# A change to a kernel

A Trainium2 kernel in Tile for eight cores. Each change is traced through the code before it is run; then its result is given, and at the end why.

## The inputs

From the reference program:

~~~python
D_MODEL = 1024
BATCH = 1
SEQ = 512
DEPTH = 2
M_HEADS = 4
M_HEAD_DIM = D_MODEL // 8
M_WIDTH = M_HEADS * M_HEAD_DIM
M_CHUNK = 64
DA_HEADS = 4
DA_HEAD_DIM = D_MODEL // 16
DA_V_DIM = 2 * DA_HEAD_DIM
DA_QK_WIDTH = DA_HEADS * 2 * DA_HEAD_DIM
DA_WIDTH = DA_HEADS * DA_V_DIM
Q_BLOCK = 128
REL_BUCKETS = 32
REL_MAX_DIST = 128
CONV_WIDTH = 3
CONV_DIM = D_MODEL
MOE_GROUPS = 4
EXPERTS_PER_GROUP = 4
N_EXPERTS = MOE_GROUPS * EXPERTS_PER_GROUP
EXPERT_TOP_K = 2
EXPERT_FF = D_MODEL // 2
NORM_EPS = 1e-6
N_EVEN_LAYERS = (DEPTH + 1) // 2
N_ODD_LAYERS = DEPTH // 2
EVEN_SPLITS = [M_WIDTH, M_WIDTH, M_WIDTH, M_WIDTH, M_HEADS, M_HEADS, DA_QK_WIDTH, DA_QK_WIDTH, DA_WIDTH]
EVEN_IN = sum(EVEN_SPLITS)
kernel_name = "hybrid_mlstm_diffattn_shortconv_hmoe"
_drawn_inputs = setup_float32
def setup_float32(seed: int = 0) -> dict:
    key = jax.random.key(0)
    ks = iter(jax.random.split(key, 32))
    nrm = lambda shape, s: jax.random.normal(next(ks), shape, jnp.float32) * s
    D = D_MODEL
    fg_base = jnp.linspace(3.0, 6.0, M_HEADS, dtype=jnp.float32)
    return {
        "x": nrm((BATCH, SEQ, D), 1.0),
        "rel_bias": nrm((REL_BUCKETS, DA_HEADS), 0.5),
        "norm_mix": 1.0 + nrm((DEPTH, D), 0.02),
        "norm_ffn": 1.0 + nrm((DEPTH, D), 0.02),
        "norm_final": 1.0 + nrm((D,), 0.02),
        "w_in_even": nrm((N_EVEN_LAYERS, D, EVEN_IN), D ** -0.5),
        "w_out_even": nrm((N_EVEN_LAYERS, M_WIDTH + DA_WIDTH, D), (M_WIDTH + DA_WIDTH) ** -0.5),
        "m_igate_b": nrm((N_EVEN_LAYERS, M_HEADS), 0.1),
        "m_fgate_b": fg_base[None, :] + nrm((N_EVEN_LAYERS, M_HEADS), 0.1),
        "m_head_norm": 1.0 + nrm((N_EVEN_LAYERS, M_WIDTH), 0.02),
        "lam_q1": nrm((N_EVEN_LAYERS, DA_HEAD_DIM), 0.1),
        "lam_k1": nrm((N_EVEN_LAYERS, DA_HEAD_DIM), 0.1),
        "lam_q2": nrm((N_EVEN_LAYERS, DA_HEAD_DIM), 0.1),
        "lam_k2": nrm((N_EVEN_LAYERS, DA_HEAD_DIM), 0.1),
        "da_subln": 1.0 + nrm((N_EVEN_LAYERS, DA_V_DIM), 0.02),
        "w_in_odd": nrm((N_ODD_LAYERS, D, 3 * CONV_DIM), D ** -0.5),
        "conv_w": nrm((N_ODD_LAYERS, CONV_WIDTH, CONV_DIM), CONV_WIDTH ** -0.5),
        "w_out_odd": nrm((N_ODD_LAYERS, CONV_DIM, D), CONV_DIM ** -0.5),
        "router_group_w": nrm((DEPTH, D, MOE_GROUPS), D ** -0.5),
        "router_group_b": nrm((DEPTH, MOE_GROUPS), 0.01),
        "router_expert_w": nrm((DEPTH, D, N_EXPERTS), D ** -0.5),
        "router_expert_b": nrm((DEPTH, N_EXPERTS), 0.01),
        "exp_w_gate": nrm((DEPTH, N_EXPERTS, D, EXPERT_FF), D ** -0.5),
        "exp_w_up": nrm((DEPTH, N_EXPERTS, D, EXPERT_FF), D ** -0.5),
        "exp_w_down": nrm((DEPTH, N_EXPERTS, EXPERT_FF, D), EXPERT_FF ** -0.5),
    }
def setup_float32(seed=0):
    import zlib
    import numpy as np
    out = dict(_drawn_inputs(seed))
    spreads = {}
    factors = {'norm_final': 23.765,
     'm_igate_b': 64.0,
     'm_head_norm': 15.016,
     'lam_q1': 6.454,
     'router_group_b': 14.236,
     'router_expert_b': 42.384,
     'lam_q2': 2.754,
     'da_subln': 4.356,
     'norm_ffn': 4.067}
    for name, (base, spread) in spreads.items():
        noise = np.random.default_rng([zlib.crc32(name.encode()), seed]).standard_normal(out[name].shape)
        drawn = base * np.exp(spread * noise) if base else spread * noise
        out[name] = __import__('jax').numpy.asarray(drawn.astype(out[name].dtype))
    for name, factor in factors.items():
        out[name] = (out[name] * factor).astype(out[name].dtype)
    return out
def setup_inputs():
    return {k: jnp.asarray(v).astype(jnp.bfloat16) for k, v in setup_float32(0).items()}
~~~

## The kernel

This version passes the check below. Parts that the changes do not touch are left out, as marked.

~~~python
import math
import ml_dtypes
import numpy as np
import concourse.bass as bass
from concourse import mybir
BF = mybir.dt.bfloat16
F32 = mybir.dt.float32
OP = mybir.AluOpType
AF = mybir.ActivationFunctionType
AX = mybir.AxisListType
GROUPS = [list(range(8))]
ALL8 = ("core_a", "core_b", "hbm")
EPS = 1e-6
LAM_INIT = 0.8 - 0.6 * math.exp(0.0)
BIG = 1e30
GSC = 2.0 ** 60
CAP = 104
def input_shard_spec():
    return {
        "exp_w_gate": (None, ALL8, None, None),
        "exp_w_up": (None, ALL8, None, None),
        "exp_w_down": (None, ALL8, None, None),
    }
def _bucket(n):
    n = np.maximum(n, 0)
    nf = np.maximum(n, 1).astype(np.float32)
    large = 16 + (np.log(nf / np.float32(16)) / np.float32(math.log(8.0)) * np.float32(16)).astype(np.int32)
    return np.where(n < 16, n, np.minimum(large, 31))
# ... lines 29 to 58 left out
def kernel(tc, ins, outs):
    nc = tc.nc
    V, S, T, G, Y = nc.vector, nc.scalar, nc.tensor, nc.gpsimd, nc.sync
# ... lines 62 to 77 left out
    rv_d = nc.dram_tensor("rvec_scratch", [1, 384], F32)
# ... lines 79 to 85 left out
    cst, wts, wep, act, psp = [p.__enter__() for p in pools]
    def ps(shape=(128, 512), dtype=F32, name="ps"):
        return psp.tile(list(shape), dtype, name=name, tag="ps")
    def sb(shape, dtype, name, pool=None, tag=None):
        return (pool or act).tile(list(shape), dtype, name=name, tag=tag or name)
    def warm(n, w=512):
        pw_ = ps(name="warm")
        for _ in range(n):
            tc.keep_in_program_order(T.matmul(pw_[:, 0:w], lhsT=zb[:, 0:128], rhs=zb[:, 0:w], start=True, stop=True))
# ... lines 95 to 100 left out
    def rsqrt(o, i):
        G.tensor_tensor(out=o, in0=i, in1=nhalf[:, 0:o.shape[1]], op=OP.pow)
# ... lines 103 to 134 left out
    def C(name):
        o, n = cfo[name]
        return cf[:, o:o + n]
    def B(name):
        o, n = cbo[name]
        return cb[:, o:o + n]
# ... lines 141 to 146 left out
    for n_, nm in enumerate(("lam_q1", "lam_k1", "lam_q2", "lam_k2")):
# ... lines 148 to 163 left out
    we, wep2 = {}, {}
    XK = {"g": ("exp_w_gate", 8), "u": ("exp_w_up", 8), "d": ("exp_w_down", 4)}
    def load_experts(l, which, gate=None):
        for e, nm in which:
            key, kk = XK[nm]
            if (l, nm) not in wep2:
                wep2[l, nm] = sb([128, 2, kk, 4096 // kk], BF, f"we{l}{nm}", wep, tag="we")
            t_ = wep2[l, nm][:, e]
            if gate is not None:
                V.tensor_copy(t_[:, 0, 0:1], gate)
            Y.dma_start(out=t_, in_=ins[key][l, e].rearrange("(k p) c -> p k c", p=128))
            we[l, e, nm] = t_
# ... lines 176 to 207 left out
        V.tensor_tensor_reduce(out=junk[0][:], in0=xt[:, i, :], in1=xt[:, i, :], scale=1.0, scalar=0.0,
                               op0=OP.mult, op1=OP.add, accum_out=ss4[:, i:i + 1])
# ... lines 210 to 212 left out
        V.scalar_tensor_tensor(out=xhl[:, k, 1, :], in0=p_, scalar=vec[:, k:k + 1],
                               in1=xhl[:, k, 0, :], op0=OP.mult, op1=OP.subtract)
# ... lines 215 to 217 left out
    V.tensor_scalar(out=ms4[:], in0=ss4[:], scalar1=1.0 / 1024, scalar2=EPS, op0=OP.mult, op1=OP.add)
# ... lines 219 to 226 left out
    def qk(k, which):
        for hl in range(2):
            T.matmul(pqk[which][:], lhsT=(wq, wk)[which][:, k, :], rhs=xhl[:, k, hl, :], start=(k == 0 and hl == 0),
                     stop=(k == 7 and hl == 1))
# ... lines 231 to 250 left out
    V.tensor_tensor(out=qT[:], in0=pqk[0][:], in1=rsb[:], op=OP.mult)
    kT = sb([128, 512], F32, "kT", mxp)
    V.tensor_tensor(out=kT[:], in0=pqk[1][:], in1=rsb[:], op=OP.mult)
    snd = sb([128, 8, 64], F32, "snd", mxp)
    def send_transposed(att, i0, n):
        pT = ps(name="pT")
        for i in range(i0, i0 + n):
            T.transpose(pT[:, (i - i0) * 128:(i - i0 + 1) * 128], att[:, i, :], C("ident"))
        S.activation(out=snd[:, 2 * i0:2 * (i0 + n), :].rearrange("p s t -> p (s t)"), in_=pT[:, 0:n * 128], func=AF.Copy)
# ... lines 260 to 264 left out
    def out_gates(h0):
        po_ = ps(name="pog")
        for h_ in (h0, h0 + 1):
            for k in range(8):
                for hl in range(2):
                    T.matmul(po_[:, (h_ - h0) * 64:(h_ - h0 + 1) * 64], lhsT=wog[:, k, h_ * 128:(h_ + 1) * 128],
                             rhs=xow[:, k, hl, :], start=(k == 0 and hl == 0), stop=(k == 7 and hl == 1))
        return po_
    def out_gates_evac(h0, po_):
        V.tensor_tensor(out=og[:, h0:h0 + 2], in0=po_[:, 0:128].rearrange("p (h t) -> p h t", h=2),
                        in1=rso_[:].unsqueeze(1).to_broadcast([128, 2, 64]), op=OP.mult)
    cmp = tc.If(pid < 4)
    with cmp as cond:
# ... lines 278 to 290 left out
        V.tensor_tensor(out=gt[:], in0=pgt_[:, 0:8].rearrange("p (i g) -> p i g", g=2),
                        in1=rs4[:].unsqueeze(2).to_broadcast([128, 4, 2]), op=OP.mult)
        def vx_tile(i):
            pvx = ps(name="pvx")
            for k in range(8):
                for hl in range(2):
                    T.matmul(pvx[:, 0:128], lhsT=xhl[:, k, hl, i * 128:(i + 1) * 128], rhs=wv[:, k, :],
                             start=(k == 0 and hl == 0), stop=(k == 7 and hl == 1))
            S.activation(out=vx[:, i, 0:128], in_=pvx[:, 0:128], func=AF.Copy, scale=rs4[:, i:i + 1])
        fg = sb([128, 4], F32, "m_fg", ap_)
        V.tensor_scalar(out=fg[:], in0=gt[:, :, 1], scalar1=small[:, 1:2], scalar2=None, op0=OP.add)
        af = sb([128, 4], F32, "m_af", ap_)
        V.scalar_tensor_tensor(out=af[:], in0=fg[:], scalar=-1.0, in1=fg[:], op0=OP.mult, op1=OP.min)
# ... lines 304 to 311 left out
        V.tensor_scalar(out=ig[:], in0=gt[:, :, 0], scalar1=small[:, 0:1], scalar2=None, op0=OP.add)
        lf = sb([128, 4], F32, "m_lf", ap_)
        V.scalar_tensor_tensor(out=lf[:], in0=fg[:], scalar=0.0, in1=lnf[:], op0=OP.min, op1=OP.subtract)
        pSs = []
        def scores(j):
            pS = ps(name="pS")
            n = 512 - 128 * j
            T.matmul(pS[:, 0:n], lhsT=kT[:, j * 128:(j + 1) * 128], rhs=qT[:, j * 128:512], start=True, stop=True)
            pSs.append(pS)
# ... lines 321 to 329 left out
        V.tensor_tensor(out=a_[:], in0=ig[:], in1=Fc[:], op=OP.subtract)
# ... lines 331 to 335 left out
        M = sb([128, 512], F32, "m_M", ap_)
        V.tensor_tensor_scan(out=M[:], data0=pA[:], data1=zz[:], initial=0.0, op0=OP.max, op1=OP.max)
# ... lines 338 to 345 left out
        V.tensor_tensor(out=mm[:], in0=pM[:, 0:4], in1=Fc[:], op=OP.add)
# ... lines 347 to 350 left out
        V.tensor_tensor(out=Md[:], in0=M[:].rearrange("p (i t) -> p i t", i=4),
                        in1=C("mask").unsqueeze(1).to_broadcast([128, 4, 128]), op=OP.add)
        W = {}
        for j in range(4):
            n = 512 - 128 * j
            E = sb([128, n], F32, f"m_E{j}", ap_)
# ... lines 357 to 395 left out
    with cond.Else():
# ... lines 397 to 399 left out
        def vd_tile(i):
            pvx = ps(name="pvx")
            for k in range(8):
                for hl in range(2):
                    T.matmul(pvx[:, 0:128], lhsT=xhl[:, k, hl, i * 128:(i + 1) * 128], rhs=wv[:, k, :],
                             start=(k == 0 and hl == 0), stop=(k == 7 and hl == 1))
            S.activation(out=vd[:, i, :], in_=pvx[:, 0:128], func=AF.Copy, scale=rs4[:, i:i + 1])
# ... lines 407 to 414 left out
        V.scalar_tensor_tensor(out=lam[:], in0=le[:, 0:1], scalar=LAM_INIT, in1=le[:, 1:2], op0=OP.add, op1=OP.subtract)
        nlam = sb([128, 1], F32, "d_nlam", ap_)
        V.tensor_scalar(out=nlam[:], in0=lam[:], scalar1=-1.0, scalar2=None, op0=OP.mult)
        sub2 = sb([128, 128], F32, "d_sub2", ap_)
        G.tensor_scalar(out=sub2[:], in0=sub[:], scalar1=1.0 - LAM_INIT, scalar2=None, op0=OP.mult)
        st_ = {}
        def d_scores(qt):
            nk = (qt + 1) * 128
            st_[qt] = {"pS": []}
            for i2 in range(2):
                pS = ps(name="pS")
                T.matmul(pS[:, 0:nk], lhsT=qT[64 * i2:64 * i2 + 64, qt * 128:(qt + 1) * 128],
                         rhs=kT[64 * i2:64 * i2 + 64, 0:nk], start=True, stop=True)
                st_[qt]["pS"].append(pS)
        d_scores(3)
        BB = sb([128, 512], F32, "d_BB", ap_)
        c31 = sb([128, 1], F32, "d_c31", ap_)
        V.tensor_scalar(out=c31[:], in0=rb31[:, bass.ds(head, 1)], scalar1=8.0, scalar2=None, op0=OP.mult)
        V.memset(BB[:, 0:256], 0.0)
        V.tensor_scalar(out=BB[:, 0:256], in0=BB[:, 0:256], scalar1=c31[:], scalar2=None, op0=OP.add)
# ... lines 435 to 438 left out
        def d_soft(qt):
# ... lines 440 to 456 left out
            A = sb([128, nk], F32, f"d_A{qt}", ap_)
# ... lines 458 to 461 left out
        def d_trans(qt):
            nk = (qt + 1) * 128
            pT = ps(name="pAT")
            for j in range(qt + 1):
                T.transpose(pT[:, j * 128:(j + 1) * 128], st_[qt]["A"][:, j * 128:(j + 1) * 128], C("ident"))
            AT = sb([128, nk], F32, f"d_AT{qt}", ap_)
            S.activation(out=AT[:], in_=pT[:, 0:nk], func=AF.Copy)
            st_[qt]["AT"] = AT
        def d_out(qt):
            pO = ps(name="pO")
            for j in range(qt + 1):
                T.matmul(pO[:, 0:128], lhsT=st_[qt]["AT"][:, j * 128:(j + 1) * 128], rhs=vd[:, j, :], start=(j == 0), stop=(j == qt))
            jk = sb([128, 128], F32, f"d_jk{qt}", ap_)
            so = sb([128, 1], F32, f"d_so{qt}", ap_)
            S.activation(out=jk[:], in_=pO[:, 0:128], func=AF.Square, scale=128.0 ** -0.5, accum_out=so[:])
            mo_ = sb([128, 1], F32, f"d_mo{qt}", ap_)
            V.scalar_tensor_tensor(out=mo_[:], in0=st_[qt]["e2"][:], scalar=EPS, in1=so[:], op0=OP.mult, op1=OP.add)
            rso = sb([128, 1], F32, f"d_rso{qt}", ap_)
            rsqrt(rso[:], mo_[:])
            V.scalar_tensor_tensor(out=att[:, qt, :], in0=pO[:, 0:128], scalar=rso[:], in1=sub2[:], op0=OP.mult, op1=OP.mult)
# ... lines 482 to 504 left out
    def allgather(dst, src, pat="R p f -> S p R f"):
        with tc.collective(replica_groups=GROUPS, shared_outs=[dst], sems=1) as cc:
            inc = cc.remote_dma_broadcast_einops(dst, src, remote_sem=cc.sems[0], repeat=pat)
            cc.wait_inc(cc.sems[0], inc, acquire=[dst])
    def alltoall(dst, src):
        with tc.collective(replica_groups=GROUPS, shared_outs=[dst], sems=1) as cc:
            inc = cc.remote_dma_broadcast_einops(dst, src, remote_sem=cc.sems[0], rearrange="R p S f -> S p R f")
            cc.wait_inc(cc.sems[0], inc, acquire=[dst])
# ... lines 513 to 522 left out
        V.tensor_scalar(out=r1[:], in0=pp[:, 0:1], scalar1=1.0 / 1024, scalar2=EPS, op0=OP.mult, op1=OP.add)
# ... lines 524 to 526 left out
    def out_proj(lhs, wo, order=tuple(range(8))):
        po = ps(name="po")
        for n_, k in enumerate(order):
            for hl in range(2):
                for j in range(2):
                    T.matmul(po[64 * j:64 * j + 64, :], lhsT=lhs(k, hl), rhs=wo[:, k, j * 512:(j + 1) * 512],
                             start=(n_ == 0 and hl == 0), stop=(n_ == 7 and hl == 1))
        return po
# ... lines 535 to 548 left out
        hg2 = sb([128, 4], F32, "hg2", mxp)
        V.tensor_scalar(out=hg2[:], in0=vec[:, 56:60], scalar1=0.5, scalar2=None, op0=OP.mult)
        V.scalar_tensor_tensor(out=og[:], in0=og[:], scalar=1.0, in1=hg2[:].unsqueeze(2).to_broadcast([128, 4, 64]),
                               op0=OP.add, op1=OP.mult)
# ... lines 553 to 556 left out
    V.tensor_tensor(out=rcv[:, 0:4, :], in0=rcv[:, 0:4, :], in1=og[:], op=OP.mult)
    V.tensor_tensor(out=rhl[:, 1, 4:8, :], in0=rcv[:, 4:8, :], in1=rhl[:, 0, 4:8, :], op=OP.subtract)
    S.activation(out=rhl[:, 0, 0:4, :], in_=rcv[:, 0:4, :], func=AF.Copy)
    V.tensor_tensor(out=rhl[:, 1, 0:4, :], in0=rcv[:, 0:4, :], in1=rhl[:, 0, 0:4, :], op=OP.subtract)
# ... lines 561 to 563 left out
    bp = bp_cm.__enter__()
    pools.append(bp_cm)
    x1 = sb([128, 512], F32, "x1")
    V.tensor_tensor(out=x1[:], in0=po[:], in1=xres[:], op=OP.add)
    def moe(l, xx, nhl, after_cal=None, on_chunk=None):
        L = f"_{l}"
        hall = sb([128, nhl, 8, 512], BF, "hall" + L, tag="hall")
        cal = sb([128, 8, 2], F32, "cal" + L)
        sel = sb([128, 8, 2], BF, "sel" + L)
        with tc.collective(replica_groups=GROUPS, shared_outs=[hall[:], sel[:], cal[:]], sems=nhl + 2) as cc:
            warm(5)
            hs = sb([128, nhl, 512], BF, "hs" + L, tag="hs")
            sqx = sb([128, 512], F32, "njunk" + L, tag="njunk")
            s1x = sb([128, 1], F32, "nssx" + L)
# ... lines 578 to 581 left out
            V.tensor_scalar(out=hs[:, 0, :], in0=hf0[:], scalar1=rs[:], scalar2=None, op0=OP.mult)
            i0 = cc.remote_dma_broadcast_einops(hall[:, 0], hs[:, 0, :], remote_sem=cc.sems[0], repeat="R p f -> S p R f")
            pxt = ps(name="pxt")
            for k2 in range(4):
# ... lines 586 to 597 left out
            gm = sb([128, 1], F32, "gm" + L)
            V.tensor_reduce(out=gm[:], in_=lg[:, 0:4], axis=AX.X, op=OP.max)
            em_ = sb([128, 16], F32, "elm" + L)
            V.scalar_tensor_tensor(out=em_[:].rearrange("p (g e) -> p g e", g=4),
                                   in0=lg[:, 0:4].unsqueeze(2).to_broadcast([128, 4, 4]), scalar=gm[:],
                                   in1=lg[:, 4:20].rearrange("p (g e) -> p g e", g=4), op0=OP.subtract, op1=OP.add)
            t8 = sb([128, 8], F32, "t8" + L)
            V.max(t8[:], em_[:])
            sls = sb([128, 16], BF, "sls" + L)
            V.tensor_scalar(out=sls[:], in0=em_[:], scalar1=t8[:, 1:2], scalar2=None, op0=OP.is_ge)
            i1 = cc.remote_dma_broadcast_einops(sel[:], sls[:].rearrange("p (s e) -> p s e", s=8), remote_sem=cc.sems[1],
                                                rearrange="R p S f -> S p R f")
            if nhl == 2:
                V.scalar_tensor_tensor(out=hs[:, 1, :], in0=hf0[:], scalar=rs[:], in1=hs[:, 0, :], op0=OP.mult,
                                       op1=OP.subtract)
                i2 = cc.remote_dma_broadcast_einops(hall[:, 1], hs[:, 1, :], remote_sem=cc.sems[2], repeat="R p f -> S p R f")
            ed = sb([128, 16], F32, "ed" + L)
            V.tensor_scalar(out=ed[:], in0=em_[:], scalar1=t8[:, 0:1], scalar2=None, op0=OP.subtract)
            ee = sb([128, 16], F32, "ee" + L)
            S.activation(out=ee[:], in_=ed[:], func=AF.Exp)
            gd = sb([128, 4], F32, "gd" + L)
            V.tensor_scalar(out=gd[:], in0=lg[:, 0:4], scalar1=gm[:], scalar2=None, op0=OP.subtract)
            ge = sb([128, 4], F32, "ge" + L)
            gs = sb([128, 1], F32, "gs" + L)
# ... lines 622 to 635 left out
            warm(8)
            ovf = sb([128, 8, 512], BF, "ovf" + L, tag="ovf", pool=bp)
            tc.keep_in_program_order(G.memset(ovf[:], 0.0))
            cc.wait_inc(cc.sems[1], i1, acquire=[sel[:]])
            pp = ps(name="ppos")
            T.matmul(pp[:, 0:16], lhsT=B("tri"), rhs=sel[:].rearrange("p r e -> p (r e)"), start=True, stop=False)
            for r in range(7):
                T.matmul(pp[:, 2 * (r + 1):16].rearrange("p (r e) -> p r e", e=2), lhsT=B("on"),
# ... lines 644 to 647 left out
            P = sb([128, 8, 2, CAP], BF, "P" + L, tag="P", pool=bp)
            for re_ in range(16):
                V.tensor_scalar(out=P[:, re_ // 2, re_ % 2, :], in0=B("iota")[:, 0:CAP], scalar1=pos[:, re_:re_ + 1], scalar2=None,
                                op0=OP.is_equal)
            sr = sb([128, 2], BF, "sr" + L)
            with nc.allow_low_precision(reason="counts up to 8 are exact"):
                V.tensor_reduce(out=sr[:], in_=sel[:].rearrange("p r e -> p e r"), axis=AX.X, op=OP.add)
            pcn = ps(name="pcn")
            T.matmul(pcn[:, 0:2], lhsT=B("on"), rhs=sr[:], start=True, stop=True)
            cnm = sb([128, 1], F32, "cnm" + L)
            V.tensor_reduce(out=cnm[:], in_=pcn[:, 0:2], axis=AX.X, op=OP.max)
            cnr = sb([128, 4], F32, "cnr" + L)
            for i in range(4):
                V.tensor_scalar(out=cnr[:, i:i + 1], in0=cnm[:], scalar1=float(CAP + 128 * i), scalar2=None, op0=OP.is_gt)
            cnf = sb([128, 1], F32, "cnf" + L)
            V.tensor_reduce(out=cnf[:], in_=cnr[:], axis=AX.X, op=OP.add)
            cni = sb([128, 1], mybir.dt.int32, "cni" + L)
            V.tensor_copy(cni[:], cnf[:])
            c3 = sb([128, 8, 2, 3], BF, "c3" + L)
            cr1 = sb([128, 8, 2], F32, "cr1" + L)
            cc.wait_inc(cc.sems[0], i0, acquire=[hall[:, 0]])
            if nhl == 2:
                cc.wait_inc(cc.sems[2], i2, acquire=[hall[:, 1]])
            cc.wait_inc(cc.sems[-1], i3, acquire=[cal[:]])
        G.tensor_copy(c3[:, :, :, 0], cal[:])
        G.tensor_tensor(out=cr1[:], in0=cal[:], in1=c3[:, :, :, 0], op=OP.subtract)
        G.tensor_copy(c3[:, :, :, 1], cr1[:])
        G.tensor_tensor(out=c3[:, :, :, 2], in0=cr1[:], in1=c3[:, :, :, 1], op=OP.subtract)
        if after_cal:
            after_cal(cal[:, 0, 0:1])
        N2 = 2 * CAP
        hg = sb([128, 8, nhl, N2], BF, "hg" + L, tag="hg", pool=bp)
        F4 = 4 * CAP
        tgs = [sb([128, 512], F32, f"tg{e}" + L, tag=f"tg{e}", pool=bp) for e in range(2)]
        sgs = [sb([128, 512], F32, f"sg{e}" + L, tag=f"sg{e}", pool=bp) for e in range(2)]
        aab = [sb([128, 1024], BF, f"aa{e}" + L, tag=f"aa{e}", pool=bp) for e in range(2)]
        aas = [a_[:, 0:nhl * F4].rearrange("p (h f) -> p h f", h=nhl) for a_ in aab]
        ytb = [sb([128, nhl, 2, 512], BF, f"yt{e}" + L, tag=f"yt{e}", pool=bp) for e in range(2)]
        ys = [y_[0:CAP] for y_ in ytb]
        PTb = sb([128, 8, 2, 64], BF, "PT" + L, tag="PT", pool=bp)
        PT = PTb[0:CAP]
        def overflow():
            rounds = nc.values_load(cni[0:1, 0:1], min_val=0, max_val=4)
            with tc.If(rounds > 0):
                posd = sb([128, 2, 8], F32, "posd")
                V.tensor_scalar(out=posd[:], in0=pos[:].rearrange("p (r e) -> p e r", e=2), scalar1=float(CAP), scalar2=None,
                                op0=OP.subtract)
                calT = sb([128, 2, 8], F32, "calT")
                V.tensor_scalar(out=calT[:], in0=cal[:].rearrange("p r e -> p e r"), scalar1=0.25, scalar2=None, op0=OP.mult)
                pos2, cal2 = sb([128, 8], F32, "pos2"), sb([128, 8], F32, "cal2")
                w2 = sb([128, 2], F32, "w2")
                P2 = aab[1][:].rearrange("p (r s) -> p r s", r=8)
                hg2 = ytb[0][:].rearrange("p h j (k s) -> p h j k s", k=4)
                aa2 = aab[0][:, 0:nhl * 512].rearrange("p (h f) -> p h f", h=nhl)
                y2 = ytb[1][:].rearrange("p h j c -> p h (j c)")
                st1 = sgs[0][:].bitcast(BF).rearrange("p (r c) -> p r c", r=8)
                st2 = sgs[1][:].bitcast(BF).rearrange("p (r c) -> p r c", r=8)
                st3 = tgs[1][:].bitcast(BF)
                tg, sg, wac = tgs[0][:, 0:128], tgs[0][:, 128:256], tgs[0][:, 256:384]
                P2s, PT2 = PTb[:, 0:1].rearrange("p r e t -> p (r e t)"), PTb[:, 1, 0, :]
                with tc.For_i(0, rounds):
                    with tc.For_i(0, 2) as ei:
                        V.tensor_copy(pos2[:], posd[:, bass.ds(ei, 1), :].squeeze(1))
                        V.tensor_copy(cal2[:], calT[:, bass.ds(ei, 1), :].squeeze(1))
                        for r in range(8):
                            V.tensor_scalar(out=P2[:, r, :], in0=B("iota"), scalar1=pos2[:, r:r + 1], scalar2=None,
                                            op0=OP.is_equal)
                        V.tensor_scalar(out=wac, in0=P2[:, 0, :], scalar1=cal2[:, 0:1], scalar2=None, op0=OP.mult)
                        for r in range(1, 8):
                            V.scalar_tensor_tensor(out=wac, in0=P2[:, r, :], scalar=cal2[:, r:r + 1], in1=wac, op0=OP.mult,
                                                   op1=OP.add)
                        pw = ps(name="pw2")
                        T.matmul(pw[:, 0:1], lhsT=wac, rhs=C("ones")[:, 0:1], start=True, stop=True)
                        V.tensor_copy(w2[:, 0:1], pw[:, 0:1])
                        with tc.For_i(0, nhl) as hi:
                            with tc.For_i(0, 4) as ki:
                                V.tensor_copy(st1, hall[:, bass.ds(hi, 1), :, bass.ds(ki * 128, 128)].squeeze(1))
                                for j in range(2):
                                    pg = ps(name="pg2")
                                    for r in range(8):
                                        T.matmul(pg[:, 0:128], lhsT=st1[64 * j:64 * j + 64, r, :],
                                                 rhs=P2[64 * j:64 * j + 64, r, :], start=(r == 0), stop=(r == 7))
                                    V.tensor_copy(hg2[:, bass.ds(hi, 1), j, bass.ds(ki, 1), :].squeeze(1).squeeze(1), pg[:, 0:128])
                        with tc.For_i(0, 4) as mi:
                            pp_ = {}
                            for nm, st_ in (("g", st1), ("u", st2)):
                                wt = wep2[l, nm][:].rearrange("p e k c -> p (e k) c")
                                V.tensor_copy(st_, wt[:, bass.ds(ei * 8, 8), bass.ds(mi * 128, 128)])
                                pp_[nm] = ps(name="pgu2")
                                for k in range(8):
                                    for hl in range(nhl):
                                        T.matmul(pp_[nm][:, 0:128], lhsT=st_[:, k, :], rhs=hg2[:, hl, k // 4, k % 4, :],
                                                 start=(k == 0 and hl == 0), stop=(k == 7 and hl == nhl - 1))
                            S.activation(out=tg, in_=pp_["g"][:, 0:128], func=AF.Tanh, scale=0.5)
                            V.scalar_tensor_tensor(out=sg, in0=tg, scalar=1.0, in1=pp_["g"][:, 0:128], op0=OP.add, op1=OP.mult)
                            V.tensor_tensor(out=sg, in0=sg, in1=pp_["u"][:, 0:128], op=OP.mult)
                            V.tensor_copy(st3[:, 0:128], sg)
                            V.tensor_copy(aa2[:, 0, bass.ds(mi * 128, 128)], st3[:, 0:128])
                            if nhl == 2:
                                V.tensor_tensor(out=aa2[:, 1, bass.ds(mi * 128, 128)], in0=sg, in1=st3[:, 0:128], op=OP.subtract)
                        with tc.For_i(0, 4) as ji:
                            wt = wep2[l, "d"][:].rearrange("p e m c -> p (e m) c")
                            sd = st1.rearrange("p r c -> p (r c)").rearrange("p (m c) -> p m c", m=4)
                            V.tensor_copy(sd, wt[:, bass.ds(ei * 4, 4), bass.ds(ji * 256, 256)])
                            py = ps(name="py2")
                            for mt in range(4):
                                for hl in range(nhl):
                                    T.matmul(py[:, 0:256], lhsT=aa2[:, hl, mt * 128:(mt + 1) * 128], rhs=sd[:, mt, :],
                                             start=(mt == 0 and hl == 0), stop=(mt == 3 and hl == nhl - 1))
                            V.tensor_scalar(out=st3[:, 0:256], in0=py[:, 0:256], scalar1=w2[:, 0:1], scalar2=None, op0=OP.mult)
                            V.tensor_copy(y2[:, 0, bass.ds(ji * 256, 256)], st3[:, 0:256])
                            if nhl == 2:
                                V.scalar_tensor_tensor(out=y2[:, 1, bass.ds(ji * 256, 256)], in0=py[:, 0:256], scalar=w2[:, 0:1],
                                                       in1=st3[:, 0:256], op0=OP.mult, op1=OP.subtract)
                        with tc.For_i(0, 8) as ri:
                            V.tensor_copy(P2s, P2[:, bass.ds(ri, 1), :].squeeze(1))
                            pt_ = ps([128, 1024], BF, "ptp2")
                            T.transpose(pt_[:, 0:128], P2s, B("ident"))
                            V.tensor_copy(PT2, pt_[:, 0:64])
                            pc = ps(name="pc2")
                            for hl in range(nhl):
                                for j in range(2):
                                    T.matmul(pc[64 * j:64 * j + 64, :], lhsT=PT2, rhs=y2[:, hl, j * 512:(j + 1) * 512],
                                             start=(hl == 0), stop=(hl == nhl - 1))
                            V.tensor_copy(sgs[1][:], ovf[:, bass.ds(ri, 1), :].squeeze(1))
                            V.tensor_tensor(out=ovf[:, bass.ds(ri, 1), :].squeeze(1), in0=pc[:], in1=sgs[1][:], op=OP.add)
                    V.tensor_scalar(out=posd[:], in0=posd[:], scalar1=-128.0, scalar2=None, op0=OP.add)
        for hl in range(nhl):
            for m_ in range(2):
                pg = [[ps(name="pg"), ps(name="pg")] for j in range(2)]
                for r in range(8):
                    for k2 in range(2):
                        for j in range(2):
                            c0 = (2 * m_ + k2) * 128
                            T.matmul(pg[j][k2][:, 0:N2], lhsT=hall[64 * j:64 * j + 64, hl, r, c0:c0 + 128],
                                     rhs=P[64 * j:64 * j + 64, r].rearrange("p e s -> p (e s)"),
                                     start=(r == 0), stop=(r == 7))
                if hl == 0 and m_ == 0:
                    overflow()
                for k2 in range(2):
                    for j in range(2):
                        o_ = hg[:, 4 * j + 2 * m_ + k2, hl, :]
                        if j == 0:
                            S.activation(out=o_, in_=pg[j][k2][:, 0:N2], func=AF.Copy)
                        else:
                            V.tensor_copy(o_, pg[j][k2][:, 0:N2])
        def gu(e, nm):
            p_ = ps(name="p" + nm)
            for mt in range(4):
                for k in range(8):
                    for hl in range(nhl):
                        T.matmul(p_[:, mt * CAP:(mt + 1) * CAP], lhsT=we[l, e, nm][:, k, mt * 128:(mt + 1) * 128],
                                 rhs=hg[:, k, hl, e * CAP:(e + 1) * CAP], start=(k == 0 and hl == 0),
                                 stop=(k == 7 and hl == nhl - 1))
            return p_
        for e in range(2):
            pgt, put = gu(e, "g"), gu(e, "u")
            tg, sg, aa = tgs[e][:, 0:F4], sgs[e][:, 0:F4], aas[e]
            S.activation(out=tg, in_=pgt[:, 0:F4], func=AF.Tanh, scale=0.5)
            V.scalar_tensor_tensor(out=sg, in0=tg, scalar=1.0, in1=pgt[:, 0:F4], op0=OP.add, op1=OP.mult)
            if nhl == 2:
                V.tensor_tensor(out=tg, in0=sg, in1=put[:, 0:F4], op=OP.mult)
                S.activation(out=aa[:, 0, :], in_=tg, func=AF.Copy)
                V.tensor_tensor(out=aa[:, 1, :], in0=tg, in1=aa[:, 0, :], op=OP.subtract)
            else:
                V.tensor_tensor(out=aa[:, 0, :], in0=sg, in1=put[:, 0:F4], op=OP.mult)
            if e == 0:
                pw = ps(name="pw")
                for e2 in range(2):
                    for r in range(8):
                        T.matmul(pw[0:CAP, 3 * e2:3 * e2 + 3], lhsT=P[:, r, e2, :], rhs=c3[:, r, e2, :], start=(r == 0),
                                 stop=(r == 7))
                wsl = sb([CAP, 2], F32, "wsl" + L)
                V.tensor_reduce(out=wsl[:], in_=pw[0:CAP, 0:6].rearrange("p (e c) -> p e c", c=3), axis=AX.X, op=OP.add)
                wsl2 = sb([CAP, 2], F32, "wsl2" + L)
                V.tensor_scalar(out=wsl2[:], in0=wsl[:], scalar1=0.25, scalar2=None, op0=OP.mult)
                for hf_ in range(2):
                    pt_ = ps([128, 1024], BF, "ptp")
                    for r in range(4):
                        for e2 in range(2):
                            c0 = (r * 2 + e2) * 128
                            T.transpose(pt_[0:CAP, c0:c0 + 128], P[:, hf_ * 4 + r, e2, :], B("ident"))
                    V.tensor_copy(PT[:, hf_ * 4:hf_ * 4 + 4].rearrange("p r e t -> p (r e) t"),
                                  pt_[0:CAP, :].rearrange("p (q d t) -> p q d t", d=2, t=64)[:, :, 0, :])
        ch = ((0, 256), (256, 128), (384, 128))
        nq = len(ch)
        cdt = F32 if nhl == 2 else BF
        cs_ = sb([128, 8 * 512], cdt, "cs" + L, tag="hall")
        cr = sb([128, 8 * 512], cdt, "cr" + L, wts, tag="wo")
        csq = [cs_[:, 8 * c0:8 * (c0 + w)].rearrange("p (r c) -> p r c", r=8) for c0, w in ch]
        crq = [cr[:, 8 * c0:8 * (c0 + w)].rearrange("p (r c) -> p r c", r=8) for c0, w in ch]
        xo = sb([128, 512], F32, "xmoe" + L)
        def down(e, q):
            c0, w = ch[q]
            py = ps(name="py")
            for mt in range(4):
                wd = we[l, e, "d"][:, mt, :].rearrange("p (j c) -> p j c", j=2)[:, :, c0:c0 + w]
                for hl in range(nhl):
                    T.matmul(py[0:CAP, 0:2 * w].rearrange("p (j c) -> p j c", j=2), lhsT=aas[e][:, hl, mt * CAP:(mt + 1) * CAP],
                             rhs=wd, start=(mt == 0 and hl == 0), stop=(mt == 3 and hl == nhl - 1))
            y_ = ys[e][:, :, :, c0:c0 + w]
            p3 = py[0:CAP, 0:2 * w].rearrange("p (j c) -> p j c", j=2)
            S.activation(out=y_[:, 0], in_=p3, func=AF.Copy, scale=wsl2[:, e:e + 1])
            if nhl == 2:
                V.scalar_tensor_tensor(out=y_[:, 1], in0=p3, scalar=wsl2[:, e:e + 1], in1=y_[:, 0],
                                       op0=OP.mult, op1=OP.subtract)
        parts = []
        with tc.collective(replica_groups=GROUPS, shared_outs=[cr[:]], sems=nq) as cc:
            inc = []
            def combine(q):
                c0, w = ch[q]
                rn_ = 512 // w
                for rp in range(8 // rn_):
                    pc = ps(name="pc")
                    for rr in range(rn_):
                        r = rp * rn_ + rr
                        for e in range(2):
                            for hl in range(nhl):
                                for j in range(2):
                                    T.matmul(pc[64 * j:64 * j + 64, rr * w:(rr + 1) * w], lhsT=PT[:, r, e, :],
                                             rhs=ys[e][:, hl, j, c0:c0 + w],
                                             start=(e == 0 and hl == 0), stop=(e == 1 and hl == nhl - 1))
                    rs_ = slice(rn_ * rp, rn_ * (rp + 1))
                    V.tensor_tensor(out=csq[q][:, rs_, :], in0=pc[:].rearrange("p (r c) -> p r c", r=rn_),
                                         in1=ovf[:, rs_, c0:c0 + w], op=OP.add)
                inc.append(cc.remote_dma_broadcast_einops(crq[q], csq[q], remote_sem=cc.sems[q],
                                                          rearrange="R p S f -> S p R f"))
# ... lines 875 to 916 left out
    def load_wi(gate):
        load_experts(0, ((0, "d"), (1, "d")), gate)
        V.tensor_copy(wi_o[:, 0, 0:3072:1024], gate.to_broadcast([128, 3]))
        for c3 in (1, 2, 0):
            Y.dma_start(out=wi_o[:, :, c3 * 1024:(c3 + 1) * 1024],
                        in_=ins["w_in_odd"][0, :, c3 * 1024:(c3 + 1) * 1024].rearrange("(k p) c -> p k c", p=128))
        load_experts(1, ((0, "g"),))
# ... lines 924 to 929 left out
        V.tensor_tensor(out=xg[:, c0:c0 + w], in0=x2[:, c0:c0 + w], in1=gmx[:, c0:c0 + w], op=OP.mult)
# ... lines 931 to 937 left out
        V.tensor_tensor(out=hv[1], in0=p4, in1=hv[0], op=OP.subtract)
# ... lines 939 to 943 left out
    def conv_mm(ks, hls):
        for hl in hls:
            for k2 in ks:
                for k in (k2, 4 + k2):
                    for c3 in (1, 2):
                        for j in range(2):
                            T.matmul(pcu[c3][64 * j:64 * j + 64, :], lhsT=hc[:, hl, k, :],
                                     rhs=wi_o[:, k, c3 * 1024 + j * 512:c3 * 1024 + (j + 1) * 512],
                                     start=(k == 0 and hl == 0), stop=(k == 7 and hl == 1))
# ... lines 953 to 960 left out
    V.scalar_tensor_tensor(out=z[:], in0=pcu[2][:], scalar=rs[:], in1=cg[:], op0=OP.mult, op1=OP.mult)
    pbg = ps(name="pbg")
    def bg(cts):
        for ct in cts:
            for k in range(8):
                for hl in range(2):
                    T.matmul(pbg[:, ct * 64:(ct + 1) * 64], lhsT=wi_o[:, k, ct * 128:(ct + 1) * 128], rhs=hc[:, hl, k, :],
                             start=(k == 0 and hl == 0), stop=(k == 7 and hl == 1))
# ... lines 969 to 997 left out
    V.tensor_tensor(out=zm[:], in0=zall[:], in1=selp[:].unsqueeze(2).to_broadcast([128, 8, 16]), op=OP.mult)
    V.tensor_reduce(out=zh[:], in_=zm[:].rearrange("p r (k t) -> p k t r", t=2), axis=AX.X, op=OP.add)
    hz = sb([128, 8, 2], F32, "hz", bp)
    V.tensor_tensor(out=hz[:], in0=zh[:], in1=cw[0].unsqueeze(2).to_broadcast([128, 8, 2]), op=OP.mult)
# ... lines 1002 to 1004 left out
    V.tensor_tensor(out=zc[:, :, 0:2], in0=zc[:, :, 0:2], in1=hz[:], op=OP.add)
    V.tensor_tensor(out=zc[:, :, 0], in0=zc[:, :, 0], in1=h1[:], op=OP.add)
# ... lines 1007 to 1009 left out
        V.tensor_tensor(out=vf[:, ks], in0=pbg[:, 256 * h_:256 * h_ + 256].rearrange("p (k t) -> p k t", k=4),
                        in1=zc[:, ks], op=OP.mult)
        S.activation(out=vc[:, 0, ks], in_=vf[:, ks], func=AF.Copy)
        V.tensor_tensor(out=vc[:, 1, ks], in0=vf[:, ks], in1=vc[:, 0, ks], op=OP.subtract)
# ... lines 1014 to 1016 left out
    V.scalar_tensor_tensor(out=x3[:], in0=po[:], scalar=rs[:], in1=x2[:], op0=OP.mult, op1=OP.add)
# ... lines 1018 to 1036 left out
~~~

## The check

Each version is built for the chip and then run in the instruction-level simulator with its race detector on. The run must end, and the outputs must be finite and agree with the reference within bounds. A version can fail by a data race, a semaphore race, a deadlock, NaN or inf, wrong values, a read of memory that it has not written, or a refusal by the build. The simulator fills memory that was never written with NaN and refuses most reads of bytes that still belong to an earlier tile. Tile gives a tile its slot at its first write; tiles of one tag take their slots in the order in which the code first writes them, while other ready work may be reordered; a deadlock over slots is found when the kernel is built.

## Change 1, to the kernel above

~~~diff
--- before.py
+++ after.py
@@ -654,15 +654,8 @@
                 V.tensor_reduce(out=sr[:], in_=sel[:].rearrange("p r e -> p e r"), axis=AX.X, op=OP.add)
             pcn = ps(name="pcn")
             T.matmul(pcn[:, 0:2], lhsT=B("on"), rhs=sr[:], start=True, stop=True)
-            cnm = sb([128, 1], F32, "cnm" + L)
-            V.tensor_reduce(out=cnm[:], in_=pcn[:, 0:2], axis=AX.X, op=OP.max)
-            cnr = sb([128, 4], F32, "cnr" + L)
-            for i in range(4):
-                V.tensor_scalar(out=cnr[:, i:i + 1], in0=cnm[:], scalar1=float(CAP + 128 * i), scalar2=None, op0=OP.is_gt)
-            cnf = sb([128, 1], F32, "cnf" + L)
-            V.tensor_reduce(out=cnf[:], in_=cnr[:], axis=AX.X, op=OP.add)
             cni = sb([128, 1], mybir.dt.int32, "cni" + L)
-            V.tensor_copy(cni[:], cnf[:])
+            V.tensor_reduce(out=cni[:], in_=pcn[:, 0:2], axis=AX.X, op=OP.max)
             c3 = sb([128, 8, 2, 3], BF, "c3" + L)
             cr1 = sb([128, 8, 2], F32, "cr1" + L)
             cc.wait_inc(cc.sems[0], i0, acquire=[hall[:, 0]])
@@ -676,19 +669,29 @@
         if after_cal:
             after_cal(cal[:, 0, 0:1])
         N2 = 2 * CAP
-        hg = sb([128, 8, nhl, N2], BF, "hg" + L, tag="hg", pool=bp)
+        hgb = sb([128, 32 * CAP], BF, "hg" + L, tag="hg", pool=bp)
+        hg = hgb[:, 0:16 * nhl * CAP].rearrange("p (k h s) -> p k h s", k=8, h=nhl)
+        ovp = (0, 0, 4) if l == 0 else (0, 0, 4)
         F4 = 4 * CAP
         tgs = [sb([128, 512], F32, f"tg{e}" + L, tag=f"tg{e}", pool=bp) for e in range(2)]
         sgs = [sb([128, 512], F32, f"sg{e}" + L, tag=f"sg{e}", pool=bp) for e in range(2)]
         aab = [sb([128, 1024], BF, f"aa{e}" + L, tag=f"aa{e}", pool=bp) for e in range(2)]
         aas = [a_[:, 0:nhl * F4].rearrange("p (h f) -> p h f", h=nhl) for a_ in aab]
-        ytb = [sb([128, nhl, 2, 512], BF, f"yt{e}" + L, tag=f"yt{e}", pool=bp) for e in range(2)]
-        ys = [y_[0:CAP] for y_ in ytb]
+        ytb = [sb([128, 2048], BF, f"yt{e}" + L, tag=f"yt{e}", pool=bp) for e in range(2)]
+        ys = [y_[0:CAP, 0:nhl * 1024].rearrange("p (h j c) -> p h j c", h=nhl, j=2) for y_ in ytb]
         PTb = sb([128, 8, 2, 64], BF, "PT" + L, tag="PT", pool=bp)
         PT = PTb[0:CAP]
         def overflow():
-            rounds = nc.values_load(cni[0:1, 0:1], min_val=0, max_val=4)
-            with tc.If(rounds > 0):
+            cnt = nc.values_load(cni[0:1, 0:1], min_val=0, max_val=512)
+            with tc.If(cnt > CAP):
+                cnr = sb([128, 5], F32, "cnr")
+                V.tensor_copy(cnr[:, 4:5], cni[:])
+                for i in range(4):
+                    V.tensor_scalar(out=cnr[:, i:i + 1], in0=cnr[:, 4:5], scalar1=float(CAP + 128 * i), scalar2=None, op0=OP.is_gt)
+                cnf = sb([128, 1], F32, "cnf")
+                V.tensor_reduce(out=cnf[:], in_=cnr[:, 0:4], axis=AX.X, op=OP.add)
+                rni = sb([128, 1], mybir.dt.int32, "rni")
+                V.tensor_copy(rni[:], cnf[:])
                 posd = sb([128, 2, 8], F32, "posd")
                 V.tensor_scalar(out=posd[:], in0=pos[:].rearrange("p (r e) -> p e r", e=2), scalar1=float(CAP), scalar2=None,
                                 op0=OP.subtract)
@@ -696,15 +699,16 @@
                 V.tensor_scalar(out=calT[:], in0=cal[:].rearrange("p r e -> p e r"), scalar1=0.25, scalar2=None, op0=OP.mult)
                 pos2, cal2 = sb([128, 8], F32, "pos2"), sb([128, 8], F32, "cal2")
                 w2 = sb([128, 2], F32, "w2")
-                P2 = aab[1][:].rearrange("p (r s) -> p r s", r=8)
-                hg2 = ytb[0][:].rearrange("p h j (k s) -> p h j k s", k=4)
-                aa2 = aab[0][:, 0:nhl * 512].rearrange("p (h f) -> p h f", h=nhl)
-                y2 = ytb[1][:].rearrange("p h j c -> p h (j c)")
-                st1 = sgs[0][:].bitcast(BF).rearrange("p (r c) -> p r c", r=8)
-                st2 = sgs[1][:].bitcast(BF).rearrange("p (r c) -> p r c", r=8)
-                st3 = tgs[1][:].bitcast(BF)
+                P2 = ytb[1][:].bitcast(F32).rearrange("p (r s) -> p r s", r=8)
+                hg2 = ytb[0][:].bitcast(F32).rearrange("p (j k s) -> p j k s", j=2, k=4)
+                y2 = ytb[0][:].bitcast(F32)
+                aa2 = tgs[1]
+                st = hgb[:, 0:2048].bitcast(F32)
+                st8 = st.rearrange("p (r c) -> p r c", r=8)
+                st4 = st.rearrange("p (m c) -> p m c", m=4)
                 tg, sg, wac = tgs[0][:, 0:128], tgs[0][:, 128:256], tgs[0][:, 256:384]
-                P2s, PT2 = PTb[:, 0:1].rearrange("p r e t -> p (r e t)"), PTb[:, 1, 0, :]
+                P2s, PT2 = PTb[:, 0:1].rearrange("p r e t -> p (r e t)"), tgs[0][:, 384:448]
+                rounds = nc.values_load(rni[0:1, 0:1], min_val=1, max_val=4)
                 with tc.For_i(0, rounds):
                     with tc.For_i(0, 2) as ei:
                         V.tensor_copy(pos2[:], posd[:, bass.ds(ei, 1), :].squeeze(1))
@@ -719,71 +723,63 @@
                         pw = ps(name="pw2")
                         T.matmul(pw[:, 0:1], lhsT=wac, rhs=C("ones")[:, 0:1], start=True, stop=True)
                         V.tensor_copy(w2[:, 0:1], pw[:, 0:1])
-                        with tc.For_i(0, nhl) as hi:
-                            with tc.For_i(0, 4) as ki:
-                                V.tensor_copy(st1, hall[:, bass.ds(hi, 1), :, bass.ds(ki * 128, 128)].squeeze(1))
-                                for j in range(2):
-                                    pg = ps(name="pg2")
-                                    for r in range(8):
-                                        T.matmul(pg[:, 0:128], lhsT=st1[64 * j:64 * j + 64, r, :],
-                                                 rhs=P2[64 * j:64 * j + 64, r, :], start=(r == 0), stop=(r == 7))
-                                    V.tensor_copy(hg2[:, bass.ds(hi, 1), j, bass.ds(ki, 1), :].squeeze(1).squeeze(1), pg[:, 0:128])
+                        with tc.For_i(0, 4) as ki:
+                            if nhl == 2:
+                                V.tensor_tensor(out=st8, in0=hall[:, 0, :, bass.ds(ki * 128, 128)],
+                                                in1=hall[:, 1, :, bass.ds(ki * 128, 128)], op=OP.add)
+                            else:
+                                V.tensor_copy(st8, hall[:, 0, :, bass.ds(ki * 128, 128)])
+                            for j in range(2):
+                                pg = ps(name="pg2")
+                                for r in range(8):
+                                    T.matmul(pg[:, 0:128], lhsT=st8[64 * j:64 * j + 64, r, :],
+                                             rhs=P2[64 * j:64 * j + 64, r, :], start=(r == 0), stop=(r == 7))
+                                V.tensor_copy(hg2[:, j, bass.ds(ki, 1), :].squeeze(1), pg[:, 0:128])
                         with tc.For_i(0, 4) as mi:
                             pp_ = {}
-                            for nm, st_ in (("g", st1), ("u", st2)):
+                            for nm in ("g", "u"):
                                 wt = wep2[l, nm][:].rearrange("p e k c -> p (e k) c")
-                                V.tensor_copy(st_, wt[:, bass.ds(ei * 8, 8), bass.ds(mi * 128, 128)])
+                                V.tensor_copy(st8, wt[:, bass.ds(ei * 8, 8), bass.ds(mi * 128, 128)])
                                 pp_[nm] = ps(name="pgu2")
                                 for k in range(8):
-                                    for hl in range(nhl):
-                                        T.matmul(pp_[nm][:, 0:128], lhsT=st_[:, k, :], rhs=hg2[:, hl, k // 4, k % 4, :],
-                                                 start=(k == 0 and hl == 0), stop=(k == 7 and hl == nhl - 1))
+                                    T.matmul(pp_[nm][:, 0:128], lhsT=st8[:, k, :], rhs=hg2[:, k // 4, k % 4, :],
+                                             start=(k == 0), stop=(k == 7))
                             S.activation(out=tg, in_=pp_["g"][:, 0:128], func=AF.Tanh, scale=0.5)
                             V.scalar_tensor_tensor(out=sg, in0=tg, scalar=1.0, in1=pp_["g"][:, 0:128], op0=OP.add, op1=OP.mult)
-                            V.tensor_tensor(out=sg, in0=sg, in1=pp_["u"][:, 0:128], op=OP.mult)
-                            V.tensor_copy(st3[:, 0:128], sg)
-                            V.tensor_copy(aa2[:, 0, bass.ds(mi * 128, 128)], st3[:, 0:128])
-                            if nhl == 2:
-                                V.tensor_tensor(out=aa2[:, 1, bass.ds(mi * 128, 128)], in0=sg, in1=st3[:, 0:128], op=OP.subtract)
+                            V.tensor_tensor(out=aa2[:, bass.ds(mi * 128, 128)], in0=sg, in1=pp_["u"][:, 0:128], op=OP.mult)
                         with tc.For_i(0, 4) as ji:
                             wt = wep2[l, "d"][:].rearrange("p e m c -> p (e m) c")
-                            sd = st1.rearrange("p r c -> p (r c)").rearrange("p (m c) -> p m c", m=4)
-                            V.tensor_copy(sd, wt[:, bass.ds(ei * 4, 4), bass.ds(ji * 256, 256)])
+                            V.tensor_copy(st4, wt[:, bass.ds(ei * 4, 4), bass.ds(ji * 256, 256)])
                             py = ps(name="py2")
                             for mt in range(4):
-                                for hl in range(nhl):
-                                    T.matmul(py[:, 0:256], lhsT=aa2[:, hl, mt * 128:(mt + 1) * 128], rhs=sd[:, mt, :],
-                                             start=(mt == 0 and hl == 0), stop=(mt == 3 and hl == nhl - 1))
-                            V.tensor_scalar(out=st3[:, 0:256], in0=py[:, 0:256], scalar1=w2[:, 0:1], scalar2=None, op0=OP.mult)
-                            V.tensor_copy(y2[:, 0, bass.ds(ji * 256, 256)], st3[:, 0:256])
-                            if nhl == 2:
-                                V.scalar_tensor_tensor(out=y2[:, 1, bass.ds(ji * 256, 256)], in0=py[:, 0:256], scalar=w2[:, 0:1],
-                                                       in1=st3[:, 0:256], op0=OP.mult, op1=OP.subtract)
+                                T.matmul(py[:, 0:256], lhsT=aa2[:, mt * 128:(mt + 1) * 128], rhs=st4[:, mt, :],
+                                         start=(mt == 0), stop=(mt == 3))
+                            V.tensor_scalar(out=y2[:, bass.ds(ji * 256, 256)], in0=py[:, 0:256], scalar1=w2[:, 0:1], scalar2=None,
+                                            op0=OP.mult)
                         with tc.For_i(0, 8) as ri:
                             V.tensor_copy(P2s, P2[:, bass.ds(ri, 1), :].squeeze(1))
                             pt_ = ps([128, 1024], BF, "ptp2")
                             T.transpose(pt_[:, 0:128], P2s, B("ident"))
                             V.tensor_copy(PT2, pt_[:, 0:64])
                             pc = ps(name="pc2")
-                            for hl in range(nhl):
-                                for j in range(2):
-                                    T.matmul(pc[64 * j:64 * j + 64, :], lhsT=PT2, rhs=y2[:, hl, j * 512:(j + 1) * 512],
-                                             start=(hl == 0), stop=(hl == nhl - 1))
-                            V.tensor_copy(sgs[1][:], ovf[:, bass.ds(ri, 1), :].squeeze(1))
-                            V.tensor_tensor(out=ovf[:, bass.ds(ri, 1), :].squeeze(1), in0=pc[:], in1=sgs[1][:], op=OP.add)
+                            for j in range(2):
+                                T.matmul(pc[64 * j:64 * j + 64, :], lhsT=PT2, rhs=y2[:, j * 512:(j + 1) * 512],
+                                         start=True, stop=True)
+                            V.tensor_copy(st[:, 0:512], ovf[:, bass.ds(ri, 1), :].squeeze(1))
+                            V.tensor_tensor(out=ovf[:, bass.ds(ri, 1), :].squeeze(1), in0=pc[:], in1=st[:, 0:512], op=OP.add)
                     V.tensor_scalar(out=posd[:], in0=posd[:], scalar1=-128.0, scalar2=None, op0=OP.add)
         for hl in range(nhl):
             for m_ in range(2):
                 pg = [[ps(name="pg"), ps(name="pg")] for j in range(2)]
                 for r in range(8):
+                    if (hl, m_, r) == ovp:
+                        overflow()
                     for k2 in range(2):
                         for j in range(2):
                             c0 = (2 * m_ + k2) * 128
                             T.matmul(pg[j][k2][:, 0:N2], lhsT=hall[64 * j:64 * j + 64, hl, r, c0:c0 + 128],
                                      rhs=P[64 * j:64 * j + 64, r].rearrange("p e s -> p (e s)"),
                                      start=(r == 0), stop=(r == 7))
-                if hl == 0 and m_ == 0:
-                    overflow()
                 for k2 in range(2):
                     for j in range(2):
                         o_ = hg[:, 4 * j + 2 * m_ + k2, hl, :]
~~~

### Trace

**1. Hunks in order.**
- Count: the `cnm`/`cnr`/`cnf` chain is removed; `cni` (int32) is written directly by `V.tensor_reduce` from `pcn[:, 0:2]` in PSUM.
- Buffers: `hg` becomes a view of flat `hgb` (tag `hg`, 3328 bf16); `ytb` becomes flat `[128, 2048]`; `ys` is a view.
- Overflow head: `cnt` is loaded, with `tc.If(cnt > CAP)`; `cnr`, `cnf`, `rni` are made inside, and `rounds` is loaded there with min 1.
- Overflow scratch: `P2` in `ytb[1]`, `hg2` and `y2` both in `ytb[0]`, `aa2` in `tgs[1]`, `st` in `hgb`, `PT2` in `tgs[0][:, 384:448]`, all fp32 views.
- Overflow body: high and low halves become one fp32 stream.
- Call site: `overflow()` moves between r=3 and r=4 of the first gather group.

**2. Count.** Does `cni` hold the same number as `cnm`? The same `max` over the same two columns is written once as int32. The counts are integers of at most 8·64 = 512, which fp32 holds exactly, so conversion loses nothing. VectorE may read PSUM, the output is SBUF, and there is one PSUM input. Could a low-precision check refuse it? The guarded reduce above is an `add` into BF; this one is a `max` into a 4-byte type and accumulates nothing. The Trainium skill's int32 refusal concerns reads of the accumulator, and this instruction has no accumulator output. The printed lines cannot show the builder's exact test, so a small doubt stays.

**3. Rounds.** With cnt=104, `cnt > CAP` is false; the old compare `is_gt 104` also gave zero rounds. With 105: `cnr` = 1,0,0,0, so one round. With 233: two. With 512: thresholds 104, 232, 360 and 488 are all passed, so four. Inside the If cnt is at least 105, so `min_val=1` is met. `cnr[:, 4:5]` is written from `cni` before the four compares, and the reduce reads only 0:4, all written. `rni` is written by `V.tensor_copy(rni[:], cnf[:])` before its load, and Tile supplies that wait.

**4. Sizes of the views.** `hgb`: 32·104 = 3328 bf16. With nhl=2, `0:16*2*104` is all 3328, split k=8, h=2, s=208 = N2. With nhl=1 it is 1664. `st` takes 2048 bf16 = 1024 fp32, giving 8×128 for `st8` and 4×256 for `st4`. The row of 3328 bf16 is 1664 fp32, a whole number, so partition steps stay aligned. `ytb`: 2048 bf16 = 1024 fp32, so `P2` is 8×128 and `hg2` is 2·4·128. `aa2` is 512 fp32 and mi=3 writes 384:512. `PT2` starts after `wac` ends at 384 and has 64 columns. At nhl=2 the tags keep their sizes, and the added tiles are a few words each against the removed ones. Space does not decide.

**5. Aliases: does a write destroy bytes still needed?** In one ei trip, the ki loop writes `hg2` for ki=0..3, both j, covering all eight blocks. The mi loop reads all of `hg2` and writes `aa2`; `tg`/`sg` occupy 0:256 of `tgs[0]`. The ji loop then writes `y2` over `hg2`, which has no later reader until the next ei rewrites it. The ri loop reads `P2` and `y2` and writes `P2s`, `PT2` and `st[:, 0:512]`. `P2` alone occupies `ytb[1]`, so it survives to ri=7. `wac` is consumed by the `pw2` matmul before the next trip writes it. At round 2, `posd` has fallen by 128 and the same order repeats. No needed value is overwritten.

**6. One staging buffer for "g" and "u".** The old code had `st1` and `st2`. Now the copy for "u" into `st8` follows eight "g" matmuls that read it. This is a write after a read on one tile, across VectorE and TensorE; Tile tracks that access history and adds the wait. No circle arises, since the "g" matmuls depend only on the earlier copy and `hg2`. Likewise `st4` follows the mi loop, and `st[:, 0:512]` is read by the add before the next ri rewrites it.

**7. Operands.** `st8`/`P2`, `st8`/`hg2`, `aa2`/`st4` and `PT2`/`y2` are fp32 pairs. The transpose stays bf16 on input, identity and output: `P2s` is a BF view of 128 columns, and `P2` holds only 0 or 1, so the cast is exact. Outputs are 128, 256 or 512 fp32 columns, at most one bank. For `pc`, j=0 and j=1 write partitions 0–63 and 64–127, different quadrants, so `start=True` on both clears disjoint regions. The two `pg2` tiles use different row halves but are separate PSUM tiles, which fits the Trainium skill's rule about row tiles and banks.

**8. Values.** At nhl=2, `st8` is the sum of the halves in fp32, and one product by `P2` replaces two. At nhl=1 it is a plain copy. `w2` keeps the 0.25 in `calT` and the sum over `wac`. `y2` and the activations are no longer rounded to bf16, and `ovf` gets the same bf16 add. Accuracy is not reduced.

**9. The call inside an open group.** At (0, 0, 4) the four `pg` banks hold partial sums of r=0..3. Can overflow's `start=True` clear their bits? The Trainium skill's page on PSUM limits the clear to the bank written, in the quadrants touched. The `pg` tiles are still live, since r=4..7 and their evacuation follow, so overflow tiles occupy other banks. The If takes its PSUM tiles while four are held, exactly as when the call came after r=7, since evacuation followed it then too. Each overflow tile is read within its trip, so slots return with no dependence on r=4..7.

**10. Scratch against the main path.** If the branch is taken, `hgb` holds staging bytes; evacuation later writes `hg`. All eight k and every hl are covered across m_, k2 and j before `gu` reads. If not taken, `hgb`, `ytb` and `tgs` are first filled by the main path: `PT` by both `hf_` copies, `ys` by `down` over 0:256, 256:384 and 384:512. Those are the bytes later read.

**11. Inputs of overflow.** `hall` and `cal` are acquired by the `wait_inc` calls before the collective closes. `pos` is produced in partly omitted lines, unchanged. The expert weights are read in the same tiles as before, and the first layer's "d" load is issued through `after_cal` ahead of the call. No new buffer is read before its write.

**12. Forecast.** No fault follows from the printed lines. The riskiest new access is `y2` over `hg2` with `st` inside `hgb`; the mi/ji order closes the first and the later full write of `hg` the second. Remaining doubt lies in the builder: the int32 reduce, the widening bitcast of a slice, and the register load inside the If. The forecast is a pass.

Verdict before the run: it passes the check (chance of passing: 77 in 100).

### Result

The version deadlocked.

~~~text
concourse.bass_interp.DeadlockException: Deadlock detected!
Tile wo_o_2267 (needed by I-2268, InstDMACopy from kernel.py::952) is waiting for a slot of tag 'wo' of pool 'wts' (bufs=1); all of that tag's slots are held by cr_0_1880.
Tile we1g_1196 (needed by I-1197, InstDMACopy from kernel.py::174) is waiting for a slot of tag 'we' of pool 'we' (bufs=3); all of that tag's slots are held by we0d_1187, we0g_176, we0u_178.
Tile pw2_1316 (needed by I-1242, BassTileConditionalBlock from kernel.py::686) is waiting for a slot of tag 'ps' of pool 'ps' (bufs=8); only 3 of that tag's slots are held (by pg_1208, pg_1209, pg_1210), but this control-flow block can't start until as many are free as its body uses.
If the tiles on a line above must be live at the same time, raise bufs= for their tag or give some of them another tag.
Core 0, ins I-1444, InstActivation from kernel.py::787 deadlocked waiting for instruction I-1376, InstMatmult from kernel.py::745 to complete in instruction I-1444
Core 0, ins I-1444, InstActivation from kernel.py::787 deadlocked waiting for instruction I-1343, InstMatmult from kernel.py::735 to complete in instruction I-1444
Core 0, ins I-1444, InstActivation from kernel.py::787 deadlocked waiting for instruction I-1399, InstTensorCopy from kernel.py::752 to complete in instruction I-1444
Core 0, ins I-1444, InstActivation from kernel.py::787 deadlocked waiting for instruction I-1333, InstMatmult from kernel.py::735 to complete in instruction I-1444
Core 0, ins I-1444, InstActivation from kernel.py::787 deadlocked waiting for instruction I-1374, InstTensorCopy from kernel.py::742 to complete in instruction I-1444
Core 0, ins I-1444, InstActivation from kernel.py::787 deadlocked waiting for instruction I-1366, InstMatmult from kernel.py::745 to complete in instruction I-1444
Core 0, ins I-1444, InstActivation from kernel.py::787 deadlocked waiting for instruction I-1425, InstTensorCopy from kernel.py::768 to complete in instruction I-1444
[cut]
~~~

## Why change 1 failed

Another version passed the same check. Against the failing version (the hunks that bear on the fault; one other is left out):

~~~diff
--- before.py
+++ after.py
@@ -720,7 +719,8 @@
                         for r in range(1, 8):
                             V.scalar_tensor_tensor(out=wac, in0=P2[:, r, :], scalar=cal2[:, r:r + 1], in1=wac, op0=OP.mult,
                                                    op1=OP.add)
-                        pw = ps(name="pw2")
+                        pab = [ps(name="pa2"), ps(name="pb2")]
+                        pw = pab[0]
                         T.matmul(pw[:, 0:1], lhsT=wac, rhs=C("ones")[:, 0:1], start=True, stop=True)
                         V.tensor_copy(w2[:, 0:1], pw[:, 0:1])
                         with tc.For_i(0, 4) as ki:
@@ -730,7 +730,7 @@
                             else:
                                 V.tensor_copy(st8, hall[:, 0, :, bass.ds(ki * 128, 128)])
                             for j in range(2):
-                                pg = ps(name="pg2")
+                                pg = pab[j]
                                 for r in range(8):
                                     T.matmul(pg[:, 0:128], lhsT=st8[64 * j:64 * j + 64, r, :],
                                              rhs=P2[64 * j:64 * j + 64, r, :], start=(r == 0), stop=(r == 7))
@@ -740,7 +740,7 @@
                             for nm in ("g", "u"):
                                 wt = wep2[l, nm][:].rearrange("p e k c -> p (e k) c")
                                 V.tensor_copy(st8, wt[:, bass.ds(ei * 8, 8), bass.ds(mi * 128, 128)])
-                                pp_[nm] = ps(name="pgu2")
+                                pp_[nm] = pab[nm == "u"]
                                 for k in range(8):
                                     T.matmul(pp_[nm][:, 0:128], lhsT=st8[:, k, :], rhs=hg2[:, k // 4, k % 4, :],
                                              start=(k == 0), stop=(k == 7))
@@ -750,7 +750,7 @@
                         with tc.For_i(0, 4) as ji:
                             wt = wep2[l, "d"][:].rearrange("p e m c -> p (e m) c")
                             V.tensor_copy(st4, wt[:, bass.ds(ei * 4, 4), bass.ds(ji * 256, 256)])
-                            py = ps(name="py2")
+                            py = pab[0]
                             for mt in range(4):
                                 T.matmul(py[:, 0:256], lhsT=aa2[:, mt * 128:(mt + 1) * 128], rhs=st4[:, mt, :],
                                          start=(mt == 0), stop=(mt == 3))
@@ -761,7 +761,7 @@
                             pt_ = ps([128, 1024], BF, "ptp2")
                             T.transpose(pt_[:, 0:128], P2s, B("ident"))
                             V.tensor_copy(PT2, pt_[:, 0:64])
-                            pc = ps(name="pc2")
+                            pc = pab[1]
                             for j in range(2):
                                 T.matmul(pc[64 * j:64 * j + 64, :], lhsT=PT2, rhs=y2[:, j * 512:(j + 1) * 512],
                                          start=True, stop=True)
@@ -772,7 +772,7 @@
             for m_ in range(2):
                 pg = [[ps(name="pg"), ps(name="pg")] for j in range(2)]
                 for r in range(8):
-                    if (hl, m_, r) == ovp:
+                    if (hl, m_, r) == (0, 1, 3 if l == 0 else 7):
                         overflow()
                     for k2 in range(2):
                         for j in range(2):
~~~

The deciding rule comes from the message: "this control-flow block can't start until as many are free as its body uses". The body of `overflow()` makes eight `ps` tiles: `pw2`, `pg2` twice, `pgu2` twice, `py2`, `ptp2`, `pc2`. The tag has 8 slots, so no `pg` may be live.

The change puts `st` in `hgb[:, 0:2048]`. Evacuations into `hg`, written after `overflow()`, must then follow the block's accesses; I-1444 waits on its matmuls. With nhl=2 one k spans 416 columns. The first group writes k=0, 1, 4, 5 at columns 0, 416, 1664 and 2080. Three overlap `st`; k=5 does not, so its bank can drain. That likely explains exactly three held tiles. They wait for the block, and the block for their slots. The `wo` and `we` lines are likely downstream.

The old block also made eight tiles, but its scratch avoided `hg`, so every `pg` could drain first.

`pab` plus `ptp2` needs three slots; with at most four `pg` held that is seven, which cures the cycle. The moved call follows the first group's evacuation, though, and `st`, unless the hunk left out moves it, overlays three of those four `hg` blocks at nhl=2 (k=0, 1 and 4). If the branch is taken they are destroyed; the pass suggests it was not taken (not run).

On a chip. The build stops while the instructions are being ordered, so no program exists and nothing reaches a chip.

The trace in hindsight. Step 9 went wrong: "The If takes its PSUM tiles while four are held, exactly as when the call came after r=7". It assumed that slots could come back trip by trip inside the block, and that the old block really started with four `pg` held. Neither was checked. Counting the `ps` calls gives eight of eight slots, so in the old code the `pg` tiles had to drain before the block.

Step 10 had the other half in hand, "`hgb` holds staging bytes; evacuation later writes `hg`", but treated it only as a question of values. Read as an ordering, it makes `S.activation(out=o_, ...)` wait for the block. Together the two close the cycle. Step 6's "No circle arises" holds for the body alone; it never included the evacuation outside. Step 12 repeats the slip of step 10: it counts "the later full write of `hg`" as what makes `st` safe, but that write is the one that has to wait for the block.

The call's place between r=3 and r=4 is likely not decisive: the same `st` overlap would stand with the call after r=7 (not run).

To carry over. When scratch of a conditional block moves into a buffer that later evacuations write, count every PSUM tile the block's body makes and add those already live before the block whose evacuation must now follow it; if there is at least one such live tile, the sum must fit the tag's slots.
